# A change to a kernel

A Trainium2 kernel in Tile. Each change is traced through the code before it is run; then its result is given, and at the end why.

## The inputs

From the reference program:

~~~python
D_MODEL = 1024
BATCH = 1
SEQ = 256
DEPTH = 2
POOL_WIDTH = D_MODEL // 4
POOL_WINDOWS = (2, 4, 8, 16)
POOL_GROUPS = len(POOL_WINDOWS)
POOL_GROUP_DIM = POOL_WIDTH // POOL_GROUPS
CONV_WIDTH = D_MODEL // 4
CONV_K = 3
HEAD_DIM = 64
ATTN_HEADS = 8
ATTN_WIDTH = ATTN_HEADS * HEAD_DIM
ROPE_DIM = HEAD_DIM // 4
ROPE_THETA = 500000.0
MOBA_BLOCK = 256
MOBA_TOPK = 3
Q_CHUNK = 32
N_BRANCH = 3
IN_WIDTH = POOL_WIDTH + 3 * CONV_WIDTH + 3 * ATTN_WIDTH + N_BRANCH * D_MODEL
D_FF = -(-8 * D_MODEL // (3 * 256)) * 256
EPS = 1e-6
NEG = -1e30
POS_OFFSET_MAX = 1024
CHUNK = 64
Q_BLOCK = 128
MLA_HEADS = 8
DIFF_HEADS = 4
FOX_HEADS = 4
D_MIX = (MLA_HEADS + DIFF_HEADS + FOX_HEADS) * HEAD_DIM
MLA_Q_RANK = 384
MLA_KV_RANK = 256
MLA_NOPE = 64
MLA_ROPE = 32
MLA_V = HEAD_DIM
DIFF_QK = HEAD_DIM // 2
DIFF_V = HEAD_DIM
DIFF_ROT = DIFF_QK // 4
DIFF_W = DIFF_HEADS * HEAD_DIM
FOX_W = FOX_HEADS * HEAD_DIM
N_EXPERTS = 16
N_GROUPS = 4
GROUP_SIZE = N_EXPERTS // N_GROUPS
def setup_inputs(seed=0):
    out = dict(first_inputs(seed))
    for name, value in second_inputs(seed + 1).items():
        if name != "x":
            out[name + "_2"] = value
    return out
def setup_inputs(seed=0):
    import zlib
    import numpy as np
    out = dict(_drawn_inputs(seed))
    spreads = {}
    factors = {'q_norm_w': 4.896,
     'k_norm_w': 3.933,
     'mla_q_norm_g_2': 8.0,
     'mla_kv_norm_g_2': 6.269,
     'diff_lam_q1_2': 3.51,
     'diff_lam_k1_2': 6.007,
     'diff_subln_g_2': 2.831}
    for name, (base, spread) in spreads.items():
        noise = np.random.default_rng([zlib.crc32(name.encode()), seed]).standard_normal(out[name].shape)
        drawn = base * np.exp(spread * noise) if base else spread * noise
        out[name] = jnp.asarray(drawn.astype(out[name].dtype))
    for name, factor in factors.items():
        out[name] = (out[name] * factor).astype(out[name].dtype)
    return out
~~~

## The kernel

This version passes the check below. Parts that the changes do not touch are left out, as marked.

~~~python
import math
from contextlib import ExitStack
from itertools import chain
import numpy as np
import concourse.bass as bass
import concourse.tile as tile
from concourse import mybir
from concourse._compat import with_exitstack
F32 = mybir.dt.float32
F32R = mybir.dt.float32r
BF16 = mybir.dt.bfloat16
I32 = mybir.dt.int32
AF = mybir.ActivationFunctionType
OP = mybir.AluOpType
AX = mybir.AxisListType
PSUM = bass.MemoryType.PSUM
P = 128
T = 256
D = 1024
KD = D // P
L = 2
EPS = 1e-6
LN_EPS = 1e-5
ALPHA = (2 * L) ** 0.25
D_FF = 2816
NFF = D_FF // P
IN_W = 5632
IN2_W = 2212
N_EXP = 16
D_EXP = 512
SLOTS = 64
NPAIR = N_EXP // 2
CW = {}
# ... lines 34 to 38 left out
CONST_W = _o
CONST_KEEP = CW["causal"][0]
def const_array():
    c = np.zeros((P, CONST_W), np.float32)
    def put(name, v):
        o, w = CW[name]
        c[:, o:o + w] = v
# ... lines 46 to 64 left out
def kernel_body(ctx: ExitStack, tc: tile.TileContext, A, const, out):
    nc = tc.nc
    V, S, G, PE = nc.vector, nc.scalar, nc.gpsimd, nc.tensor
    ctx.enter_context(tc.manual_schedule(engines={mybir.EngineType.PE}))
    cst = ctx.enter_context(tc.tile_pool(name="cst", bufs=1))
    units = ctx.enter_context(tc.tile_pool(name="units", bufs=1))
    tmp = ctx.enter_context(tc.tile_pool(name="tmp", bufs=6))
    sml = ctx.enter_context(tc.tile_pool(name="sml", bufs=5))
    pmm = ctx.enter_context(tc.tile_pool(name="pmm", bufs=4, space=PSUM))
    pat = ctx.enter_context(tc.tile_pool(name="pat", bufs=4, space=PSUM))
    cnt = [0]
    def nm(s):
        cnt[0] += 1
        return f"{s}_{cnt[0]}"
    def t512(dt=F32):
        return tmp.tile([P, 512], dt, tag="t", name=nm("t"))
    def small(w):
        return sml.tile([P, w], F32, tag=f"s{w}", name=nm("s"))
    def mm_bank():
        return pmm.tile([P, 512], F32, tag="mm", name=nm("mm"))
    def at_bank():
        return pat.tile([P, 512], F32, tag="at", name=nm("at"))
    steps, posts = [], []
    def pump(n=1):
        while posts:
            posts.pop(0)()
        while n and steps:
            if next(steps[0], False) is False:
                steps.pop(0)
            else:
                n -= 1
    def behind(ins, gen):
        while True:
            with tc.issue_after(ins.ins):
                more = next(gen, False)
            if more is False:
                return
            yield
    def later(post):
        post()
        yield
    def finish():
        while posts or steps:
            pump()
    side = []
    def pace(*insts):
        while side:
            with ExitStack() as es:
                for inst in insts:
                    es.enter_context(tc.issue_after(inst.ins))
                if next(side[0], False) is not False:
                    return
            side.pop(0)
    def in_turn(*gens):
        gens = list(gens)
        while gens:
            for g in list(gens):
                if next(g, False) is False:
                    gens.remove(g)
                else:
                    yield
    def together(*gens):
        gens = list(gens)
        while gens:
            gens = [g for g in gens if next(g, False) is not False]
            if gens:
                yield
    U_STATE, U_NAT, U_HL, U_YHL, U_SPLIT, U_PROB = 0, 14, (1, 2), (3, 4), (5, 6, 7), (15, 16)
    RING_START = (17, 18, 19, 20, 21, 15, 16, 3, 4, 8, 10, 17, 18, 19, 20, 21)
    RING_ATT = (17, 18, 19, 20, 21)
    RING_FF = (17, 18, 19, 20, 21, 15, 16)
    U_ADA, U_ADA_FF = (11, 13), (3, 4)
    RING_MIX = (17, 18, 19, 20, 21)
    RING_MOE = (8, 10, 11, 0, 12, 13, 9, 17, 18, 19, 20, 21, 5, 6, 7, 3, 4)
    UNIT = {8: 2560}
    def unit(u, name, dt=F32):
        return units.tile([P, UNIT.get(u, 2048)], dt, tag=f"u{u}", name=nm(name))
    def carve(t):
        o = [0]
        def take(*shape):
            n = int(np.prod(shape))
            a = t[:, o[0]:o[0] + n]
            o[0] += n
            assert o[0] <= t.shape[1], (o[0], t.shape)
            if len(shape) == 2:
                a = a.rearrange("p (a b) -> p a b", a=shape[0])
            elif len(shape) == 3:
                a = a.rearrange("p (a b c) -> p a b c", a=shape[0], b=shape[1])
            return a
        return take
    class HL:
        def __init__(self, us, name):
            self.t = [unit(u, name, F32R).rearrange("p (k n) -> p k n", n=512)[:, 0:4] for u in us]
        def __getitem__(self, k):
            return self.t[k // 4][:, k % 4]
    ring = {"units": RING_ATT, "at": 0}
    ahead = {}
    def use_ring(us):
        ring["units"], ring["at"] = us, 0
    def oldest(us):
        n = ring["at"] % len(ring["units"])
        old = [u for u in ring["units"][n:] + ring["units"][:n] if u in us]
        return tuple(u for u in us if u not in old) + tuple(dict.fromkeys(old))
    def slot(name="raw"):
        u = ring["units"][ring["at"] % len(ring["units"])]
        ring["at"] += 1
        return unit(u, name)
    def raw(src, k, n, keep=False):
        key = (src.tensor.name, src.offset, str(src.ap))
        if key in ahead:
            return ahead.pop(key)
        v = slot()[:, :k * n].rearrange("p (k n) -> p k n", k=k)
        nc.sync.dma_start(v, src)
        if keep:
            ahead[key] = v
        return v
    def wview(w, l, r0, r1, c0, c1):
        return w[l, r0:r1, c0:c1].rearrange("(k p) n -> p k n", p=P)
    def k_chunks(w, l, K, c0, c1, keep=False):
        step = max(1, 2048 // (c1 - c0))
        return [(k0, raw(wview(w, l, k0 * P, min(K, k0 + step) * P, c0, c1), min(step, K - k0), c1 - c0, keep))
                for k0 in range(0, K, step)]
    def c_chunk(w, l, r0, r1, c):
        return raw(wview(w, l, r0, r1, c, c + 256), (r1 - r0) // P, 256)
    nsplit = [0]
    splits = list(U_SPLIT)
    def more_splits(us):
        n = nsplit[0] % len(splits)
        splits[:] = us + splits[n:] + splits[:n]
        nsplit[0] = 0
    def fewer_splits(us):
        n = nsplit[0] % len(splits)
        splits[:] = [u for u in splits[n:] + splits[:n] if u not in us]
        nsplit[0] = 0
    early, held = {}, []
    def split_early(src):
        early[src.tensor.name, src.offset, str(src.ap)] = split(src)
    def split(src):
        key = (src.tensor.name, src.offset, str(src.ap))
        if key in early:
            return early.pop(key)
        k, n = src.shape[1], src.shape[2]
        u = unit(splits[nsplit[0] % len(splits)], "split", F32R)
        nsplit[0] += 1
        h = u[:, :k * n].rearrange("p (k n) -> p k n", k=k)
        lo = u[:, 1024:1024 + k * n].rearrange("p (k n) -> p k n", k=k)
        with ExitStack() as es:
            if held:
                for inst in held.pop():
                    es.enter_context(tc.issue_after(inst.ins))
            S.copy(h, src)
            V.tensor_sub(lo, src, h)
        return h, lo
    def ws_tile(rawv, m, x, k0=0, ps=None, first=True, last=True):
        K = rawv.shape[1]
        h, lo = split(rawv[:, :, m * P:(m + 1) * P])
        if ps is None:
            ps = mm_bank()
        for k in range(K):
            PE.matmul(ps, h[:, k], x[k0 + k], start=first and k == 0, stop=False)
            PE.matmul(ps[:, :T], lo[:, k], x[k0 + k][:, :T], start=False, stop=last and k == K - 1)
        return ps
    def ws_tiles(tiles, x):
        sp = [split(r[:, :, m * P:(m + 1) * P]) for r, m in tiles]
        pss = [mm_bank() for _ in tiles]
        K = tiles[0][0].shape[1]
        for k in range(K):
            for ps, (h, lo) in zip(pss, sp):
                PE.matmul(ps, h[:, k], x[k], start=k == 0, stop=False)
                PE.matmul(ps[:, :T], lo[:, k], x[k][:, :T], start=False, stop=k == K - 1)
        return pss
    def fold(ps, dst):
        b = t512()
        return S.copy(b[:, :T], ps[:, T:]), V.tensor_add(dst, ps[:, :T], b[:, :T])
    def xs_part(ps, chunks, x, n, K, pumps=0):
        step = max(1, 1024 // n)
        for kc, v in chunks:
            for k0 in range(0, v.shape[1], step):
                kk = min(step, v.shape[1] - k0)
                h, lo = split(v[:, k0:k0 + kk])
                for i in range(2):
                    for j in range(kk):
# ... lines 247 to 252 left out
                        PE.matmul(ps[i][:, :n], xl, h[:, j], start=False, stop=z)
                    pump((pumps + i) // 2)
    def xs_gemm(chunks, x, n, pumps=0):
        ps = [mm_bank(), mm_bank()]
        xs_part(ps, chunks, x, n, chunks[-1][0] + chunks[-1][1].shape[1], pumps)
        return ps
    def to_hl(dst, src):
        S.copy(dst[:, :T], src)
        V.tensor_sub(dst[:, T:], src, dst[:, :T])
    con = cst.tile([P, CONST_KEEP], F32, name="con")
# ... lines 263 to 265 left out
    def C(name):
        o, w = CW[name]
        return con[:, o:o + w]
    ident = C("ident")
    cols = cst.tile([P, 2 * P], F32, name="cols")
    COL = {}
    row = [0]
    def stage_rows(eng, name, ap, n):
        r, m = row[0], ap.shape[0]
        for l in range(m // n):
            COL[f"{name}{l}"] = r + l * n
        eng.dma_start(stage[r // P][r % P:r % P + m, :], ap)
        row[0] = r + m
    def rows(ap):
        return ap.rearrange("l (k p) -> (l k) p", p=P)
# ... lines 281 to 288 left out
    posi = cst.tile([P, 2, 2], I32, name="posi")
# ... lines 290 to 292 left out
    def first_weights(k0):
        return [raw(wview(A["w_in"], 0, k0 * P, (k0 + 4) * P, 1024 + 512 * j, 1536 + 512 * j), 4, 512) for j in range(3)]
# ... lines 295 to 300 left out
    rbias = cst.tile([P, N_EXP], F32, name="rbias")
    fbias = cst.tile([P, L, 4], F32, name="fbias")
    rw = cst.tile([P, KD, N_EXP], F32, name="rw")
# ... lines 304 to 319 left out
    LN_NAMES = ["ln_in"] + [f"ln{j}_{l}" for j in (1, 2) for l in range(L)]
    NLR = 4 * len(LN_NAMES)
    LN_ROW = {}
# ... lines 323 to 346 left out
    pb = at_bank()
# ... lines 348 to 351 left out
    cs = cst.tile([P, KD], F32, name="cs")
    V.tensor_scalar_mul(cs, cact, 0.5)
    def mask_of(name):
        o = CW[name][0] - CONST_KEEP
        return masks[:, o:o + P]
    identb = cst.tile([P, P], BF16, name="identb")
    V.tensor_copy(identb, ident)
    causalb = cst.tile([P, P], BF16, name="causalb")
    V.tensor_copy(causalb, mask_of("causal"))
    chunkb = cst.tile([P, P], BF16, name="chunkb")
    V.tensor_copy(chunkb, mask_of("chunk"))
    beforeb = cst.tile([P, P], BF16, name="beforeb")
    V.tensor_copy(beforeb, mask_of("before"))
    ones = cst.tile([P, P], F32, name="ones")
    V.memset(ones, 1.0)
    onesb = cst.tile([P, P], BF16, name="onesb")
    V.memset(onesb, 1.0)
    epst = cst.tile([P, 3], F32, name="epst")
# ... lines 370 to 374 left out
        pb = at_bank()
# ... lines 376 to 379 left out
    def columns(i):
        pb = at_bank()
        PE.transpose(pb[:, :P], stage[i], ident)
        V.tensor_copy(cols[:, i * P:(i + 1) * P], pb[:, :P])
    columns(0)
    def col(name, i=0):
        return cols[:, COL[name] + i:COL[name] + i + 1]
    def colr(name, a, b):
        return cols[:, COL[name] + a:COL[name] + b]
    MAGIC_RSQRT = float(0x5f3759df - 2 ** 31)
    def rstd_small(dst, ms, scale, eps, w):
        v, t, y = small(w), small(w), small(w)
        ii = sml.tile([P, w], I32, tag=f"i{w}", name=nm("ii"))
        yi = sml.tile([P, w], I32, tag=f"i{w}", name=nm("yi"))
        V.tensor_scalar(v, ms, scale, eps, op0=OP.mult, op1=OP.add)
        V.tensor_scalar(ii, v.bitcast(I32), 1, None, op0=OP.logical_shift_right)
# ... lines 396 to 404 left out
    def warm(func, dep):
        S.activation(small(2)[:, 0:1], dep, func, scale=0.0, bias=epst[:, 1:2])
    def rstd_wide(ps, n):
        t = t512()
        y, z = t[:, :T], t[:, T:]
        S.activation(y, ps[:, :T], AF.Abs_reciprocal_sqrt, scale=1.0 / n, bias=epst[:, 0:1])
        V.scalar_tensor_tensor(z, ps[:, :T], n * EPS, y, op0=OP.add, op1=OP.mult)
        V.scalar_tensor_tensor(z, z, -0.5 / n, y, op0=OP.mult, op1=OP.mult)
        V.scalar_tensor_tensor(y, z, 1.5, y, op0=OP.add, op1=OP.mult)
        return y
# ... lines 415 to 429 left out
    def soft(ps, nh, scale, pt):
        mx, ng, sm, rs = small(4), small(4), small(4), small(4)
        V.reduce_max(mx[:, :nh], ps, axis=AX.X)
        V.tensor_scalar_mul(ng[:, :nh], mx[:, :nh], -scale)
        for h_ in range(nh):
            last_exp[0] = S.activation(pt[:, h_], ps[:, h_], AF.Exp, bias=ng[:, h_:h_ + 1], scale=scale, accum_out=sm[:, h_:h_ + 1])
        V.reciprocal(rs[:, :nh], sm[:, :nh])
        return rs
    def probs(sets, maskb, i, scale):
        n = P if i == 0 else T
        nh = len(sets[0][0])
        vs = [at_bank()[:, :nh * n].rearrange("p (h t) -> p h t", h=nh) for _ in sets]
        for a in range(nh):
            for v, (lhs, rhs, _) in zip(vs, sets):
                PE.matmul(v[:, a], lhs[a][:, i * P:(i + 1) * P], rhs[a][:, :n], start=True, stop=False)
            for v in vs:
                PE.matmul(v[:, a, n - P:], identb, maskb, start=False, stop=True)
        return [soft(v, nh, scale, pt) for v, (_, _, pt) in zip(vs, sets)]
    nprob = [0]
    def prob_unit():
        nprob[0] += 1
        return prob_views(unit(U_PROB[(nprob[0] - 1) % 2], "prob"))
    def prob_views(u):
        return u[:, 0:512].rearrange("p (h t) -> p h t", h=4), u[:, 512:1536].rearrange("p (h t) -> p h t", h=4)
    def attend(sets, ps, maskb, scale, E):
        rs = probs([(lhs, rhs, p[0]) for (lhs, rhs), p in zip(sets, ps)], maskb, 0, scale)
        for (p0, _), r in zip(ps, rs):
# ... lines 457 to 467 left out
        def product(heads, pts, evict):
            po = at_bank()
            for h, (v, _, _) in enumerate(heads):
                PE.matmul(po[64 * h:64 * h + 64, :T], v[:, 0], pts[h][:, :T], start=True, stop=False)
            for h, (v, _, _) in enumerate(heads):
                PE.matmul(po[64 * h:64 * h + 64, P:T], v[:, 1], pts[h][:, T:T + P], start=False, stop=True)
            evict(po)
# ... lines 475 to 491 left out
    NF = 28
    rsin = cst.tile([P, 2, NF], F32, name="rsin")
    rcos = cst.tile([P, 2, NF], F32, name="rcos")
# ... lines 495 to 515 left out
    lamt = cst.tile([P, L], F32, name="lamt")
    subc = cst.tile([P, L], F32, name="subc")
    rwg = cst.tile([P, L, KD, N_EXP], F32, name="rwg")
    rwb = cst.tile([P, L, N_EXP], F32, name="rwb")
    rws = cst.tile([P, L, N_EXP], F32, name="rws")
    lnrow = cst.tile([64, 512], F32R, name="lnrow")
    lnsel = cst.tile([64, NLR], F32R, name="lnsel")
# ... lines 523 to 547 left out
    mod = cst.tile([P, L, 48], F32, name="mod")
    def ada_out(l, j, ps):
        m = t512()[:, :P]
        V.tensor_copy(m, ps[:, :P])
        def post():
            PE.transpose(ps[:, P:T], m, ident)
            V.tensor_add(mod[:, l, 4 * j:4 * j + 4], ps[:, P:T:32], colr(f"b_ada{l}", 4 * j, 4 * j + 4))
        posts.append(post)
    def ada_pe(l, j, ch):
        ps = at_bank()
        for k0, r in ch:
            for k in range(k0, k0 + r.shape[1]):
                for q in range(4):
                    PE.matmul(ps[32 * q:32 * q + 32, :P], cs[:, k:k + 1].to_broadcast([P, 32]), r[:, k - k0, q * P:(q + 1) * P], start=k == 0, stop=k == KD - 1)
        ada_out(l, j, ps)
    def ada_side(l, us, jobs, gp=False):
        loads = {}
        def load(n, h_):
            if n < len(jobs):
                j = jobs[n][0]
                v = unit(us[h_], "ada").rearrange("p (k n) -> p k n", k=4)
                nc.gpsimd.dma_start(v, wview(A["w_ada"], l, 512 * h_, 512 * h_ + 512, 512 * j, 512 * j + 512))
                loads[n, h_] = v
# ... lines 571 to 597 left out
    def ada_end(l, j, acc):
        ps = at_bank()
        for q in range(4):
            PE.matmul(ps[32 * q:32 * q + 32, :P], ones[:, 0:32], acc[:, q * P:(q + 1) * P], start=True, stop=True)
        ada_out(l, j, ps)
    def modc(l, which, k):
        return mod[:, l, 8 * which + k:8 * which + k + 1]
    scw = cst.tile([P, 2 * L, KD], F32, name="scw")
    def norm_scale(acc=None):
        ps = at_bank()
        if acc is not None:
            PE.matmul(ps[:, :T], ones, acc, start=True, stop=False)
        for k in range(KD) if acc is None else (KD - 2, KD - 1):
            sq = t512()
            S.activation(sq[:, :T], xT[:, k], AF.Square)
            PE.matmul(ps[:, :T], ones, sq[:, :T], start=k == 0, stop=k == KD - 1)
        return rstd_wide(ps, D)
    def modulate(hl, l, which, wname, y, ks):
        sc_i, sh_i = (1, 0) if which == 0 else (4, 3)
        sw = scw[:, 2 * l + which]
        a, b = ks[0], ks[-1] + 1
        V.scalar_tensor_tensor(sw[:, a:b], mod[:, l, 8 * sc_i + a:8 * sc_i + b], 1.0, colr(f"{wname}{l}", a, b), op0=OP.add, op1=OP.mult)
        for k in ks:
            u = t512()
            sh = modc(l, sh_i, k)
            V.scalar_tensor_tensor(u[:, :T], xT[:, k], sw[:, k:k + 1], y, op0=OP.mult, op1=OP.mult)
            S.activation(hl[k][:, :T], u[:, :T], AF.Identity, bias=sh)
            V.scalar_tensor_tensor(hl[k][:, T:], u[:, :T], sh, hl[k][:, :T], op0=OP.add, op1=OP.subtract)
    def norm_T(l, which, wname, acc, fill):
        chunks = [k_chunks(A["w_ada"], l, KD, 512 * j, 512 * j + 512) for j in fill]
        need = 2 if which else 1
        ada_pe(l, fill[0], chunks[0])
        while len(posts) > 1:
            posts.pop(0)()
        y = norm_scale(acc)
        for j, ch in zip(fill[1:], chunks[1:]):
            ada_pe(l, j, ch)
            posts.pop(0)()
            need -= 1
            if need == 0:
                hl = HL(U_HL, "hl")
                modulate(hl, l, which, wname, y, range(KD))
        steps.append(later(posts.pop(0)))
        return hl
    st = [None]
    bs = [None]
    def stats(q, i=None, src=None, new=True, n=2):
        w = D // n
        if q == 0 and not i and new:
            bs[0] = small(64)[:, :12 * n].rearrange("p (i c) -> p i c", i=2)
        for i in range(2) if i is None else (i,):
            V.bn_stats(bs[0][:, i, 6 * q:6 * q + 6], src[i] if src else st[0][:, i, w * q:w * q + w])
    last_mv = [None]
    def norm_params():
        mv = last_mv[0] = small(4).rearrange("p (a b) -> p a b", a=2)
        for i in range(2):
            V.bn_aggr(mv[:, i], bs[0][:, i])
        y, h, z, rs, nb = small(2), small(2), small(2), small(2), small(2)
        S.activation(y, mv[:, :, 1], AF.Abs_reciprocal_sqrt, bias=epst[:, 2:3])
        V.tensor_scalar(h, mv[:, :, 1], LN_EPS, -0.5, op0=OP.add, op1=OP.mult)
        for i in range(2):
            V.scalar_tensor_tensor(z[:, i:i + 1], y[:, i:i + 1], h[:, i:i + 1], y[:, i:i + 1], op0=OP.mult, op1=OP.mult)
        V.scalar_tensor_tensor(rs, z, 1.5, y, op0=OP.add, op1=OP.mult)
        V.scalar_tensor_tensor(nb, mv[:, :, 0], -1.0, rs, op0=OP.mult, op1=OP.mult)
        return rs, nb
    def normalise(rs, nb, src=None):
        t = st[0]
        for q in range(2):
            sl = slice(512 * q, 512 * q + 512)
            a, b = (src[0], src[1]) if src and q else (t[:, 0, sl], t[:, 1, sl])
            last = (S.activation(t[:, 0, sl], a, AF.Identity, bias=nb[:, 0:1], scale=rs[:, 0:1]),
                    V.tensor_scalar(t[:, 1, sl], b, rs[:, 1:2], nb[:, 1:2], op0=OP.mult, op1=OP.add))
        return last
    def gain_bank(lname, v, q, pb=None):
        pb = pb or at_bank()
        r_ = LN_ROW[lname, v] + q
        PE.matmul(pb, lnsel[:, r_:r_ + 1].to_broadcast([64, P]), lnrow, start=True, stop=True)
        return pb
    def gains(lname, banks=()):
        t = st[0]
        if banks:
            banks = [gain_bank(lname, v, 0, b) for v, b in enumerate(banks)]
            yield
        for q in range(2):
            g_, b_ = banks if banks and q == 0 else [gain_bank(lname, v, q) for v in range(2)]
            for i in range(2):
                s_ = t[:, i, 512 * q:512 * q + 512]
                V.scalar_tensor_tensor(s_, s_, ALPHA, g_, op0=OP.mult, op1=OP.mult)
                V.scalar_tensor_tensor(s_, b_, ALPHA, s_, op0=OP.mult, op1=OP.add)
            yield
    def transposed(evict, qs=range(4)):
        for q in qs:
            pb = at_bank()
            for j in range(2):
                for i in range(2):
                    PE.transpose(pb[:, j * T + i * P:j * T + (i + 1) * P], st[0][:, i, (2 * q + j) * P:(2 * q + j + 1) * P], ident)
            evict(q, pb)
    def natural(q):
# ... lines 696 to 699 left out
        for i in range(2):
            pb = at_bank()
            for j in range(4):
                PE.transpose(pb[:, j * P:(j + 1) * P], xT[:, 4 * q + j, i * P:(i + 1) * P], ident)
# ... lines 704 to 711 left out
    def block1(l, acc):
        W = A["w_in"]
# ... lines 714 to 725 left out
        def normed(j, ps):
            ss = small(16)
            for i in range(2):
                sq = t512()
                S.activation(sq, ps[i], AF.Square)
                V.reduce_sum(ss[:, 8 * i:8 * i + 8], sq.rearrange("p (h d) -> p h d", h=8), axis=AX.X)
            rs = small(16)
            rstd_small(rs, ss, 1.0 / 64, EPS, 16)
            for i in range(2):
                V.tensor_mul(qkn[j][:, i], ps[i].rearrange("p (h d) -> p h d", h=8),
                             rs[:, 8 * i:8 * i + 8, None].to_broadcast([P, 8, 64]))
                G.tensor_mul(qkn[j][:, i], qkn[j][:, i], qkw[:, j, None, :].to_broadcast([P, 8, 64]))
            rope(qkn[j], rcos[:, :, 0:8], rsin[:, :, 0:8], 8)
        if l == 0:
            hl = HL(U_HL, "hl")
            ada_pe(0, 0, ada_first[0])
            ada_pe(0, 2, ada_first[2])
            pump()
            w_first.append(first_weights(4))
            use_ring(RING_ATT[3:] + RING_ATT[:3])
            modulate(hl, 0, 0, "norm1_w", acc, range(4))
            pss = [[mm_bank(), mm_bank()], [mm_bank(), mm_bank()], None]
            for j in range(3):
                if j == 2:
                    pss[2] = [at_bank(), at_bank()]
                xs_part(pss[j], [(0, w_first[0][j])], hl, 512, KD, 1)
                if j < 2:
                    ada_pe(0, 1 + 2 * j, ada_first[1 + 2 * j])
            modulate(hl, 0, 0, "norm1_w", acc, range(4, 8))
            for j in range(3):
                xs_part(pss[j], [(4, w_first[1][j])], hl, 512, KD)
                if j < 2:
                    normed(j, pss[j])
            ps = pss[2]
        else:
            use_ring(oldest(RING_FF) + (3, 4) + 40 * RING_ATT)
# ... lines 762 to 774 left out
        def attention():
            for j in range(2):
                for pr in range(0, 4, 2):
                    pb = at_bank()
                    for a in range(2):
                        for i in range(2):
# ... lines 781 to 788 left out
            def evict(a):
                return lambda po: to_hl(yhl[4 + a], po[:, :T])
# ... lines 791 to 803 left out
        for c in range(4):
            r = c_chunk(W, l, 0, D, 256 * c)
            for m in range(2):
# ... lines 807 to 811 left out
                else:
                    done = fold(ps, (up[:, m, 16:], cu[:, m], bc[:, m])[c])
                pump(((2, 1, 1, 1), (0, 2, 0, 2))[l == 0][2 * c + m] if c < 2 else 1)
                if c == 3:
                    pace(*done)
            if l == 0 and c == 2:
                columns(1)
        def pool_conv():
            pooled = cu
            for m in range(2):
# ... lines 822 to 825 left out
                    nx = t512()
                    lo = 2 * w - 1
                    G.tensor_add(nx[:, lo:272], cur[:, lo:272], cur[:, lo - w:272 - w])
                    res.append(nx)
                    cur = nx
                    w *= 2
                u = up[:, m, 16:]
                head = small(16)
                for hh in range(2):
                    sl = slice(64 * hh, 64 * hh + 64)
                    src = res[(0 if m == 0 else 2) + hh]
                    V.scalar_tensor_tensor(pooled[sl, m], src[sl, 16:272], C("invw")[sl, m:m + 1], u[sl, :], op0=OP.mult, op1=OP.subtract)
                    V.tensor_mul(head[sl], src[sl, 16:32], C("invc")[sl, 16 * m:16 * m + 16])
                    V.tensor_sub(pooled[sl, m, 0:16], head[sl], u[sl, 0:16])
                yield
            for m in range(2):
                pb = at_bank()
                PE.matmul(pb[:, :T], pwt[:, m], pooled[:, m], start=True, stop=True)
                yp = col(f"pool_scale{l}", m)
                S.activation(yhl[m][:, :T], pb[:, :T], AF.Copy, scale=yp)
                V.scalar_tensor_tensor(yhl[m][:, T:], pb[:, :T], yp, yhl[m][:, :T], op0=OP.mult, op1=OP.subtract)
                cw = [col(f"conv_w{l}", 2 * j + m) for j in range(3)]
                a_ = t512()
                S.activation(a_[:, :T], zz[:, m, 0:T], AF.Copy, scale=cw[0])
                V.scalar_tensor_tensor(a_[:, :T], zz[:, m, 1:T + 1], cw[1], a_[:, :T], op0=OP.mult, op1=OP.add)
                yield
                V.scalar_tensor_tensor(a_[:, :T], zz[:, m, 2:T + 2], cw[2], a_[:, :T], op0=OP.mult, op1=OP.add)
                G.tensor_mul(a_[:, :T], a_[:, :T], bc[:, m])
                S.copy(yhl[2 + m][:, :T], a_[:, :T])
                G.tensor_sub(yhl[2 + m][:, T:], a_[:, :T], yhl[2 + m][:, :T])
                yield
        steps.append(pool_conv())
        for j in range(12):
            r = c_chunk(W, l, 0, D, 2560 + 256 * j)
            for m in range(2):
# ... lines 861 to 864 left out
                S.activation(gates[mm // 8][:, mm % 8], f[:, :T], AF.Tanh, scale=0.5)
                pump()
                pace(*done)
            if j == 3:
                finish()
                acc_g = carve(unit(12, "acc"))
                side[:] = [together(*side, ada_side(l, U_PROB, [(8, acc_g(512), 1), (9, acc_g(512), 2)], True))]
            if l == 0 and j == 4:
                params = load_parameters(carve(unit(14, "par")))
# ... lines 874 to 876 left out
        for m in range(KD):
# ... lines 878 to 893 left out
            E = G if m < KD - 2 else V
            E.tensor_add(t0[:, :T], t0[:, :T], t0[:, T:])
            E.tensor_add(t0[:, :T], t0[:, :T], t1[:, :T])
            done = (S.activation(mhl[m][:, :T], t0[:, :T], AF.Copy, scale=0.5),
                    V.scalar_tensor_tensor(mhl[m][:, T:], t0[:, :T], 0.5, mhl[m][:, :T], op0=OP.mult, op1=OP.subtract))
            pump()
            pace(*done)
        while side:
            pace()
        finish()
        sqs = acc_g(T)
        def residual(ps, gi, m, squares=True):
            gc = modc(l, gi, m)
            b = t512()
# ... lines 908 to 922 left out
        for j in range(4):
            r = wo[j] if j < 2 else c_chunk(A["w_out"], l, 0, D, 256 * j)
            for m in range(2):
                residual(early_.pop(0) if early_ else ws_tile(r, m, mhl), 2, 2 * j + m)
        fewer_splits([11, 13])
        wg = [c_chunk(A[w_], l, 0, D, 0) for w_ in ("w_gate", "w_up")]
# ... lines 929 to 935 left out
        for j in range(11):
            rg, ru = wg if j == 0 else [c_chunk(A[w_], l, 0, D, 256 * j) for w_ in ("w_gate", "w_up")]
            early_ = ws_tiles(first, h2) if j == 0 else None
            for m in range(2):
# ... lines 940 to 949 left out
                V.scalar_tensor_tensor(ahl[k][:, T:], u_[:, :T], 0.5, ahl[k][:, :T], op0=OP.mult, op1=OP.subtract)
                pump()
                pace(*done)
        fewer_splits([14])
# ... lines 954 to 957 left out
        for j in range(4):
            banks = [mm_bank() for _ in range(2)]
            for q, (k0, k1) in enumerate(((0, 8), (8, 16), (16, 22))):
                r = c_chunk(A["w_down"], l, k0 * P, k1 * P, 256 * j)
                for m in range(2):
                    ws_tile(r, m, ahl, k0=k0, ps=banks[m], first=q == 0, last=q == 2)
                    pump()
                    pace(*done)
            for m in range(2):
                done = residual(banks[m], 5, 2 * j + m, l + 1 < L)
            if l == L - 1 and j % 2:
                steps.append(natural(j // 2))
        while side:
            pace()
        while steps:
            pump()
        return sqs
    rotary_tables()
# ... lines 976 to 978 left out
    def mixer_first(l):
        use_ring(oldest(RING_MIX)[:2])
        return k_chunks(A["w_in_2"], l, KD, 0, 384, keep=True)
    def mixer_ahead(l):
        use_ring(tuple(u for u in RING_MIX if u not in ring["units"]) + ring["units"])
        k_chunks(A["w_in_2"], l, KD, 384, 672, keep=True)
        k_chunks(A["mla_w_uq_2"], l, 3, 0, 384, keep=True)
    def hidden_T(l):
        hT = unit(U_PROB[1], "hT").rearrange("p (k t) -> p k t", k=KD)
        lg = [mm_bank(), mm_bank()]
        def ev(q, pb):
            S.copy(hT[:, 2 * q:2 * q + 2].rearrange("p k t -> p (k t)"), pb)
        def logits(ks):
            for k in ks:
                for i in range(2):
                    PE.matmul(lg[i][:, 0:N_EXP], hT[:, k, i * P:(i + 1) * P], rwg[:, l, k], start=k == 0, stop=k == KD - 1)
# ... lines 995 to 1000 left out
    def mixer(l):
        W = A["w_in_2"]
        gn = "ln_in" if l == 0 else "ln2"
        hl = HL(U_HL, "hl")
        def ev(q, pb):
            for j in range(2):
                k = 2 * q + j
                src = pb[:, j * T:(j + 1) * T]
                g_, b_ = col(f"{gn}_g0", k), col(f"{gn}_b0", k)
                S.activation(hl[k][:, :T], src, AF.Identity, scale=g_, bias=b_)
                u = t512()
                V.tensor_scalar(u[:, :T], src, g_, b_, op0=OP.mult, op1=OP.add)
                (G if j else V).tensor_sub(hl[k][:, T:], u[:, :T], hl[k][:, :T])
# ... lines 1014 to 1023 left out
        QK = [carve(unit(u, "QK")) for u in (12, 13)]
        QT, KT = [], []
# ... lines 1026 to 1030 left out
        def rank_in(ps, n, dst, kt, gname):
# ... lines 1032 to 1044 left out
            rs = sml.tile([P, 2], F32, tag="rank", name=nm("rank"))
            rstd_small(rs, ss, 1.0 / w, EPS, 2)
            def turn():
                for k in range(kt):
                    pb = at_bank()
                    for i in range(2):
                        PE.transpose(pb[:, i * P:(i + 1) * P], nat[i][:, k * P:(k + 1) * P], ident)
                    g_ = col(f"{gname}{l}", k)
                    S.activation(dst[k][:, :T], pb[:, :T], AF.Copy, scale=g_)
                    V.scalar_tensor_tensor(dst[k][:, T:], pb[:, :T], g_, dst[k][:, :T], op0=OP.mult, op1=OP.subtract)
                    yield
# ... lines 1056 to 1073 left out
        def key_rotary():
            pk = at_bank()
            for i in range(2):
                PE.matmul(pk[64:96, i * P:(i + 1) * P], krn[:, i], ident, start=True, stop=True)
            for g in range(2):
                V.tensor_copy(KT[g][64:96], pk[64:96, None, :T].to_broadcast([32, 4, T]))
            yield
        def mla_turn(g):
            for a in range(0, 4, 2):
                for d_, w_, src in ((QT[g], 96, lambda i, h_: qv[:, i, h_]), (KT[g], 64, lambda i, h_: kvv[:, i, h_, 0:64])):
                    pb = at_bank()
                    for b in range(2):
                        for i in range(2):
                            o = b * T + i * P
                            PE.transpose(pb[:w_, o:o + P], src(i, 4 * g + a + b), ident)
                    (S.copy if w_ == 96 else V.tensor_copy)(d_[:w_, a:a + 2].rearrange("p a t -> p (a t)"), pb[:w_])
                    yield
        def mla_probs(g, box):
            box.append(prob_unit())
            yield from attend([([QT[g][:96, a] for a in range(4)], [KT[g][:96, a] for a in range(4)])], box, chunkb, 96 ** -0.5, (V, V))
        def mla_out(g, box):
            def evict(pr):
                return lambda po: to_hl(ohl[2 * g + pr], po[:, :T])
            p0, p1 = box[0]
            yield from pv_T([([(kvv[:, :, 4 * g + a, 64:128], p0[:, a], p1[:, a]) for a in (2 * pr, 2 * pr + 1)], evict(pr))
                             for pr in range(2)])
        dqT, dkT = QT[0][:, 0:2], KT[0][:, 0:2]
        pd, last_prob = {}, []
        def diff_turn():
            for d_, o_ in ((dqT, 0), (dkT, 256)):
                pb = at_bank()
                for b in range(2):
                    for i in range(2):
                        PE.transpose(pb[:, b * T + i * P:b * T + (i + 1) * P], dqk[:, i, o_ + b * P:o_ + (b + 1) * P], ident)
                V.tensor_copy(d_.rearrange("p a t -> p (a t)"), pb)
                yield
# ... lines 1110 to 1126 left out
        def diff_out():
            got = []
            def evict(po):
                o = t512()
                S.copy(o[:, :T], po[:, :T])
                S.activation(o[:, T:], po[:, :T], AF.Square)
                got.append(o)
            def scaled(pr):
                pm = at_bank()
                PE.matmul(pm[:, :T], C("blk"), got[pr][:, T:], start=True, stop=True)
                y = rstd_wide(pm, 64)
                o_ = got[pr]
                V.scalar_tensor_tensor(o_[:, :T], o_[:, :T], subc[:, l:l + 1], y, op0=OP.mult, op1=OP.mult)
                to_hl(ohl[4 + pr], o_[:, :T])
# ... lines 1141 to 1166 left out
        def decay_sums(lf):
            pc = at_bank()
            PE.matmul(pc[:, 0:4], C("upto"), lf[:, 0], start=True, stop=True)
            PE.matmul(pc[:, 4:8], ones, lf[:, 0], start=True, stop=False)
            PE.matmul(pc[:, 4:8], C("upto"), lf[:, 1], start=False, stop=True)
            pcv = pc[:, 0:8].rearrange("p (a h) -> p a h", a=2)
            V.tensor_scalar_mul(faq[:, :, :, 64], pcv, 8.0)
            V.tensor_scalar_mul(fak[:, :, :, 65], pcv, -8.0)
            yield
        def fox_turn():
            for a in range(0, 4, 2):
                for d_, s_ in ((QT[1], faq), (KT[1], fak)):
                    pb = at_bank()
                    for b in range(2):
                        for i in range(2):
                            PE.transpose(pb[:66, b * T + i * P:b * T + (i + 1) * P], s_[:, i, a + b], ident)
                    (V.tensor_copy if d_ is KT[1] else S.copy)(d_[:66, a:a + 2].rearrange("p a t -> p (a t)"), pb[:66])
                    yield
        def fox_probs(box):
            box.append(prob_views(unit(10, "prob")))
            yield from attend([([QT[1][:66, a] for a in range(4)], [KT[1][:66, a] for a in range(4)])], box, causalb, 0.125, (V, V))
        def fox_out(box):
            def evict(pr):
                return lambda po: to_hl(ohl[6 + pr], po[:, :T])
            p0, p1 = box[0]
            yield from pv_T([([(fv[:, :, 64 * a:64 * a + 64], p0[:, a], p1[:, a]) for a in (2 * pr, 2 * pr + 1)], evict(pr))
                             for pr in range(2)])
# ... lines 1194 to 1217 left out
        def out(k2, j, pumps=0):
            v = wo[k2 // 2][j][1]
            xs_part(po[j], [(2 * k2, v[:, 2 * (k2 % 2):2 * (k2 % 2) + 2])], ohl, 512, KD, pumps)
        def add_out(j):
            for i in range(2):
                t = st[0][:, i, 512 * j:512 * j + 512]
                last = V.tensor_add(t, t, po[j][i])
            with tc.issue_after(last.ins):
                stats(j)
# ... lines 1227 to 1244 left out
    def moe(l, turn):
        use_ring(RING_MOE + (U_PROB[0],) + 12 * RING_MOE)
        lg = next(turn)
        hn = [unit(u, "hn", F32R).rearrange("p (a d) -> p a d", a=2) for u in U_HL]
        y = st[0]
        def r3(dt=F32):
            return small(32).rearrange("p (a e) -> p a e", a=2)
        rs, nb = norm_params()
        warm(AF.Tanh, rs[:, 0:1])
        sc, bi, c1 = r3(), r3(), r3()
        for i in range(2):
            V.scalar_tensor_tensor(c1[:, i], rws[:, l], nb[:, i:i + 1], rwb[:, l], op0=OP.mult, op1=OP.add)
        for i in range(2):
            V.scalar_tensor_tensor(sc[:, i], lg[i][:, 0:N_EXP], rs[:, i:i + 1], c1[:, i], op0=OP.mult, op1=OP.add)
        done = S.activation(sc, sc, AF.Tanh, scale=0.5)
        V.tensor_scalar(sc, sc, 1.0, 0.5, op0=OP.add, op1=OP.mult)
        V.tensor_add(bi, sc, rbias[:, None, :].to_broadcast([P, 2, N_EXP]))
        with tc.issue_after(done.ins):
            for q in range(2):
                sl = slice(512 * q, 512 * q + 512)
                for i in range(2):
                    S.activation(y[:, i, sl], y[:, i, sl], AF.Identity, bias=nb[:, i:i + 1], scale=rs[:, i:i + 1])
                for i in range(2):
                    S.copy(hn[0][:, i, sl], y[:, i, sl])
                    if q == 0:
                        G.tensor_sub(hn[1][:, i, sl], y[:, i, sl], hn[0][:, i, sl])
        b4 = bi.rearrange("p a (g j) -> p (a g) j", g=4)
        pairs = small(64)[:, :48].rearrange("p (g j) -> p g j", j=6)
        V.tensor_add(pairs[:, :, 0:3], b4[:, :, 0:3], b4[:, :, 1:4])
        V.tensor_add(pairs[:, :, 3:5], b4[:, :, 0:2], b4[:, :, 2:4])
        V.tensor_add(pairs[:, :, 5:6], b4[:, :, 0:1], b4[:, :, 3:4])
        gs, key, ing, mx = [small(8).rearrange("p (a g) -> p a g", a=2) for _ in range(4)]
        v = t512().rearrange("p (c g k j) -> p c g k j", c=4, g=8, k=4)
        other, own = b4[:, :, None, :].to_broadcast([P, 8, 4, 4]), b4[:, :, :, None].to_broadcast([P, 8, 4, 4])
        earlier = C("earlier")[:, None, :].to_broadcast([P, 8, 16])
        k3 = lambda c: v[:, c].rearrange("p g k j -> p g (k j)")
        rank = r3().rearrange("p a (g j) -> p (a g) j", g=4)
        V.reduce_max(gs.rearrange("p a g -> p (a g)"), pairs, axis=AX.X)
        V.tensor_tensor(v[:, 0], other, own, op=OP.is_gt)
        V.reduce_max(mx[:, :, 0], gs, axis=AX.X)
        V.tensor_tensor(v[:, 1], other, own, op=OP.is_equal)
        for i in range(2):
            V.scalar_tensor_tensor(key[:, i], gs[:, i], mx[:, i, 0:1], C("gkey"), op0=OP.is_ge, op1=OP.mult)
        V.tensor_mul(k3(1), k3(1), earlier)
        V.reduce_max(mx[:, :, 1], key, axis=AX.X)
        V.tensor_add(k3(0), k3(0), k3(1))
        V.tensor_tensor(ing, key, mx[:, :, 1:2].to_broadcast([P, 2, 4]), op=OP.is_equal)
        V.reduce_sum(rank, v[:, 0], axis=AX.X)
        ing4 = ing.rearrange("p a g -> p (a g)")[:, :, None].to_broadcast([P, 8, 4])
        mb = sml.tile([P, 2, N_EXP], BF16, tag="mb", name=nm("mb"), bufs=1)
        mask = sml.tile([P, 2, N_EXP], F32, tag="mask", name=nm("mask"), bufs=1)
        for m_ in (mb, mask):
            V.scalar_tensor_tensor(m_.rearrange("p a (g j) -> p (a g) j", g=4), rank, 1.5, ing4, op0=OP.is_lt, op1=OP.mult)
        gained = gains(f"ln1_{l}", [mm_bank(), mm_bank()])
        next(gained)
        pp = at_bank()
        PE.matmul(pp[:, 0:16], beforeb, mb[:, 0], start=True, stop=True)
        PE.matmul(pp[:, 16:32], onesb, mb[:, 0], start=True, stop=False)
        PE.matmul(pp[:, 16:32], beforeb, mb[:, 1], start=False, stop=True)
        PE.matmul(pp[:, 32:48], onesb, mb[:, 0], start=True, stop=False)
        PE.matmul(pp[:, 32:48], onesb, mb[:, 1], start=False, stop=True)
        pos = sml.tile([P, 2, N_EXP], F32, tag="pos", name=nm("pos"), bufs=1)
        V.scalar_tensor_tensor(pos, pp[:, 0:32].rearrange("p (a e) -> p a e", a=2), 1.0, mask, op0=OP.add, op1=OP.mult)
        def one_hot(g, pos):
            oh = sml.tile([P, 2, 4 * SLOTS], F32R, tag="oh", name=nm("oh"), bufs=2)
            for i in range(2):
                V.tensor_tensor(oh[:, i].rearrange("p (e s) -> p e s", e=4),
                                pos[:, i, 4 * g:4 * g + 4, None].to_broadcast([P, 4, SLOTS]),
                                C("count")[:, None, :].to_broadcast([P, 4, SLOTS]), op=OP.is_equal)
            return oh
        def gather(g, oh):
            xg = unit(U_PROB[(g + 1) % 2], "xg").rearrange("p (k s) -> p k s", k=KD)
            return xg, gather_steps(xg, oh)
        def gather_steps(xg, oh):
            for k in range(KD):
                ps = at_bank()
                n = 0
                for q in range(2):
                    for i in range(2):
                        PE.matmul(ps[:, :4 * SLOTS], hn[q][:, i, k * P:(k + 1) * P], oh[:, i], start=n == 0, stop=n == 3)
                        n += 1
                S.activation(xg[:, k], ps[:, :4 * SLOTS], AF.Identity, scale=col(f"ln1_g{l}", k), bias=col(f"ln1_b{l}", k))
                yield
        oh = one_hot(0, pos)
        for i in range(2):
            last = V.tensor_sub(hn[1][:, i, 512:], y[:, i, 512:], hn[0][:, i, 512:])
        xg, more = gather(0, oh)
        for _ in range(2):
            next(more)
        with tc.issue_after(last.ins):
            gate = sml.tile([P, 2, N_EXP], F32, tag="gate", name=nm("gate"), bufs=1)
            V.tensor_mul(gate, sc, mask)
            den = small(4)
            V.reduce_sum(den[:, 0:2], gate, axis=AX.X)
            V.reciprocal(den[:, 2:4], den[:, 0:2])
            V.tensor_mul(gate, gate, den[:, 2:4, None].to_broadcast([P, 2, N_EXP]))
            mx = small(4)
            V.reduce_max(mx[:, 0:1], pp[:, 32:48], axis=AX.X)
            V.tensor_scalar(mx[:, 1:4], C("count")[:, 0:3], 64.0, 0.5, op0=OP.mult, op1=OP.add)
            V.tensor_tensor(mx[:, 1:4], mx[:, 0:1].to_broadcast([P, 3]), mx[:, 1:4], op=OP.is_gt)
            V.reduce_sum(mx[:, 0:1], mx[:, 1:4], axis=AX.X)
            nri = sml.tile([P, 1], I32, tag="nri", name=nm("nri"), bufs=1)
            V.tensor_scalar_add(nri, mx[:, 0:1], 1.0)
            pos2 = sml.tile([P, 2, N_EXP], F32, tag="pos2", name=nm("pos2"), bufs=1)
            V.tensor_copy(pos2, pos)
        steps.append(behind(last, gained))
        def proj(ps, lhs, ws, nk, mid=None, more=()):
            for k in range(nk):
                if mid and k == 1:
                    mid()
                for b in range(2):
                    PE.matmul(ps[64 * b:64 * b + 64, :], lhs(k, b), ws[k][b], start=k == 0, stop=k == nk - 1)
                if k % 2:
                    for _ in range(2):
                        next(iter(more), None)
        def combine_T(p, oh):
            go = t512()
            o = (p % 2) * P
            for i in range(2):
                V.tensor_tensor(go[:, i * P:(i + 1) * P].rearrange("p (e s) -> p e s", e=2),
                                oh.bitcast(F32)[:, i, o:o + P].rearrange("p (e s) -> p e s", e=2),
                                gate[:, i, 2 * p:2 * p + 2, None].to_broadcast([P, 2, SLOTS]), op=OP.mult)
            pb = at_bank()
            for i in range(2):
                PE.transpose(pb[:, i * P:(i + 1) * P], go[:, i * P:(i + 1) * P], ident)
            V.tensor_copy(go[:, T:], pb[:, :T])
            return go[:, T:]
        def pair(p, xg, more, oh, wg, wu, wd, done=None):
            def xs(k, b):
                o = ((2 * p + b) % 4) * SLOTS
                return xg[:, k, o:o + SLOTS]
# ... lines 1376 to 1379 left out
            if done:
                pump(2)
            proj(pu, xs, wu, KD)
            th, a = t512(), t512()
            S.activation(th, pg, AF.Tanh, scale=0.5)
            V.scalar_tensor_tensor(th, th, 1.0, pg, op0=OP.add, op1=OP.mult)
            V.scalar_tensor_tensor(a, th, 0.5, pu, op0=OP.mult, op1=OP.mult)
            pump()
            pb = at_bank()
            for j in range(4):
                PE.transpose(pb[:, j * P:(j + 1) * P], a[:, j * P:(j + 1) * P], ident)
            aT = t512()
            S.copy(aT, pb)
            if done:
                warm(AF.Abs_reciprocal_sqrt, aT[:, 0:1])
            pump()
            if not done:
                got = combine_T(p, oh)
            n = len(wd)
            w = D // n
            yos = []
            def combine():
                for q, yo in enumerate(yos):
                    for i in range(2):
                        pc = at_bank()
                        PE.matmul(pc[:, :w], got[:, i * P:(i + 1) * P], yo, start=True, stop=True)
                        ys = y[:, i, w * q:w * q + w]
                        V.tensor_add(ys, ys, pc[:, :w])
                        if done:
                            done(q, i, n=n)
                    yield
# ... lines 1411 to 1424 left out
            def piece(name, k0, nk, c0, nc_):
                v = slot()[:, :2 * nk * nc_].rearrange("p (b k n) -> p b k n", b=2, k=nk)
                for b in range(2):
                    nc.sync.dma_start(v[:, b], wview(A[name][l], 2 * p + b, k0 * P, (k0 + nk) * P, c0, c0 + nc_))
                return v
# ... lines 1430 to 1474 left out
    split_early(first[0][1][:, 0:2])
    normalise(*norm_params(), st.pop())
    for l in range(L):
        moe(l, mixer(l))
# ... lines 1479 to 1491 left out
    for q in range(2):
        sl = slice(512 * q, 512 * q + 512)
        for i in range(2):
            t = st[0][:, i, sl]
            if (q, i) == (0, 1):
                continue
# ... lines 1498 to 1501 left out
_INS = ['x', 'c', 'positions', 'norm1_w', 'norm2_w', 'w_ada', 'b_ada', 'w_in', 'pool_w', 'pool_scale', 'conv_w',
# ... lines 1503 to 1507 left out
def kernel(**inputs):
# ... lines 1509 to 1512 left out
    for name in _INS:
        a = np.ascontiguousarray(inputs[name])
        arrays[f"in_{name}_dram"] = a
        aps[name] = nc.dram_tensor(f"in_{name}_dram", a.shape, mybir.dt.from_np(a.dtype), kind="ExternalInput").ap()
    c = const_array()
    arrays["in_const_dram"] = c
    const = nc.dram_tensor("in_const_dram", c.shape, F32, kind="ExternalInput").ap()
    out = nc.dram_tensor("out_0_dram", (1, T, D), F32, kind="ExternalOutput").ap()
# ... lines 1521 to 1525 left out
~~~

## The check

Each version is built for the chip and then run in the instruction-level simulator with its race detector on. The run must end, and the outputs must be finite and agree with the reference within bounds. A version can fail by a data race, a semaphore race, a deadlock, NaN or inf, wrong values, a read of memory that it has not written, or a refusal by the build. The simulator fills memory that was never written with NaN and refuses most reads of bytes that still belong to an earlier tile. Tile gives a tile its slot at its first write; tiles of one tag take their slots in the order in which the code first writes them, while other ready work may be reordered; a deadlock over slots is found when the kernel is built. The race detector takes semaphore waits and drains, with what follows from them, as order. Queue order serves between TensorE's matmuls and transposes, except in the row-tile case below; on another engine it does not order a compute instruction's write after an earlier compute instruction's read, whatever the distance. It also counts as data races, when nothing orders them, two engines on one PSUM bank and 32-partition quadrant, reads included; two matmuls from different row tiles of one tiling mode into one bank and quadrant; and two Pool instructions in which different Q7 cores both read or both write the same 16 partitions, the cores being counted from each operand's start partition. A wait on an engine's compute instruction covers its earlier compute instructions. Most reads of SBUF or PSUM bytes last written under another tensor's name are refused, padding included.

## Change 1, to the kernel above

~~~diff
--- before.py
+++ after.py
@@ -85,9 +85,11 @@
     def at_bank():
         return pat.tile([P, 512], F32, tag="at", name=nm("at"))
     steps, posts = [], []
+    aged = [0]
     def pump(n=1):
-        while posts:
+        for _ in range(min(aged[0], len(posts))):
             posts.pop(0)()
+        aged[0] = len(posts)
         while n and steps:
             if next(steps[0], False) is False:
                 steps.pop(0)
@@ -106,6 +108,10 @@
     def finish():
         while posts or steps:
             pump()
+    def busy(n, w=512):
+        pb = at_bank()
+        for _ in range(n):
+            PE.matmul(pb[:, :w], onesb, onesb[:, None, :].to_broadcast([P, w // P, P]), start=True, stop=True)
     side = []
     def pace(*insts):
         while side:
@@ -740,9 +746,11 @@
             hl = HL(U_HL, "hl")
             ada_pe(0, 0, ada_first[0])
             ada_pe(0, 2, ada_first[2])
-            pump()
+            while posts:
+                posts.pop(0)()
             w_first.append(first_weights(4))
             use_ring(RING_ATT[3:] + RING_ATT[:3])
+            busy(12)
             modulate(hl, 0, 0, "norm1_w", acc, range(4))
             pss = [[mm_bank(), mm_bank()], [mm_bank(), mm_bank()], None]
             for j in range(3):
@@ -838,6 +846,7 @@
                     V.tensor_mul(head[sl], src[sl, 16:32], C("invc")[sl, 16 * m:16 * m + 16])
                     V.tensor_sub(pooled[sl, m, 0:16], head[sl], u[sl, 0:16])
                 yield
+            yield
             for m in range(2):
                 pb = at_bank()
                 PE.matmul(pb[:, :T], pwt[:, m], pooled[:, m], start=True, stop=True)
@@ -1266,8 +1275,6 @@
                     S.activation(y[:, i, sl], y[:, i, sl], AF.Identity, bias=nb[:, i:i + 1], scale=rs[:, i:i + 1])
                 for i in range(2):
                     S.copy(hn[0][:, i, sl], y[:, i, sl])
-                    if q == 0:
-                        G.tensor_sub(hn[1][:, i, sl], y[:, i, sl], hn[0][:, i, sl])
         b4 = bi.rearrange("p a (g j) -> p (a g) j", g=4)
         pairs = small(64)[:, :48].rearrange("p (g j) -> p g j", j=6)
         V.tensor_add(pairs[:, :, 0:3], b4[:, :, 0:3], b4[:, :, 1:4])
@@ -1295,8 +1302,10 @@
         mask = sml.tile([P, 2, N_EXP], F32, tag="mask", name=nm("mask"), bufs=1)
         for m_ in (mb, mask):
             V.scalar_tensor_tensor(m_.rearrange("p a (g j) -> p (a g) j", g=4), rank, 1.5, ing4, op0=OP.is_lt, op1=OP.mult)
+        V.tensor_sub(hn[1][:, 0, 0:512], y[:, 0, 0:512], hn[0][:, 0, 0:512])
         gained = gains(f"ln1_{l}", [mm_bank(), mm_bank()])
         next(gained)
+        busy(12)
         pp = at_bank()
         PE.matmul(pp[:, 0:16], beforeb, mb[:, 0], start=True, stop=True)
         PE.matmul(pp[:, 16:32], onesb, mb[:, 0], start=True, stop=False)
@@ -1326,6 +1335,7 @@
                 S.activation(xg[:, k], ps[:, :4 * SLOTS], AF.Identity, scale=col(f"ln1_g{l}", k), bias=col(f"ln1_b{l}", k))
                 yield
         oh = one_hot(0, pos)
+        V.tensor_sub(hn[1][:, 1, 0:512], y[:, 1, 0:512], hn[0][:, 1, 0:512])
         for i in range(2):
             last = V.tensor_sub(hn[1][:, i, 512:], y[:, i, 512:], hn[0][:, i, 512:])
         xg, more = gather(0, oh)
~~~

### Trace

1. The hunks in order.
   - `pump`: a new list `aged`. Only posts already present at the previous pump are popped, and `aged[0]` is then set to the remaining length.
   - New helper `busy(n, w)`: one `at` bank and n matmuls of bf16 `onesb` into it, each `start=True, stop=True`.
   - `block1`, l == 0: `pump()` becomes a drain of `posts` only, and `busy(12)` precedes `modulate`.
   - `pool_conv`: one extra bare `yield` between its two loops.
   - `moe`: the G subtraction for q == 0 goes. Two V subtractions replace it, for i = 0 after the mask and for i = 1 after `one_hot`. `busy(12)` stands before `pp`.

2. `pump` by hand. Before, every pump emptied `posts`. Now take aged = 0 and one post appended by `ada_out`: the first pump pops min(0,1) = 0 and sets aged = 1, and the second pops it. Can `aged` be stale, since `posts.pop(0)()` also runs in `norm_T` and in the new drain? If it is too large, `min(aged[0], len(posts))` caps it, so no pop from an empty list occurs. A fresh post may then run one pump early, which is the old behaviour.

3. Does `finish` still end? `while posts or steps: pump()` with one fresh post: the first pass sets aged = 1, the second pops it, and the third test is false. A post appended by a step within pump is counted next time. It ends.

4. Is a post ever needed before it now runs? A post holds `PE.transpose(ps[:, P:T], m, ident)` and the write of `mod[:, l, 4*j:4*j+4]`. Two resources are held longer: the at bank `ps` and the t tile `m`.
   For the bank: `pat` has 4 bufs and PE is under manual schedule, so its order is code order. If four further `at_bank()` tiles were first written between `ada_out` and its post, and the other three slots could not come free before the post, the last would need the slot of `ps`, whose last reader comes after a later PE instruction. That would be a cycle.

5. Take the l == 0 start first. `ada_pe(0,0)` and `ada_pe(0,2)` leave two posts, and the drain pops both. Then `busy(12)` takes one at bank. `modulate` over ks 0..3 with which 0 uses shift columns k = 0..3 (j = 0) and scale 8+k (j = 2); both are written by the drained posts. The old `pump()` would also have advanced one entry of `steps`, if it held any. Whether `steps` holds anything there is in a left-out line, or nothing.

6. The loop over j follows: `xs_part(pss[j], ..., hl, 512, KD, 1)`, with step = 2 and v.shape[1] = 4, so k0 = 0, 2. Each k0 calls `pump((pumps+i)//2)` for i = 0, 1, if the indentation in the partly hidden lines is as it appears. That is four pumps per call, two of n = 0 and two of n = 1.
   - j = 0: there are no posts, so aged = 0. Then `ada_pe(0,1)` appends one post.
   - j = 1: the first pump ages it and the second pops it. Between them come no at banks from `xs_part`. Steps may run in the n = 1 pump, but the pop precedes the steps inside pump. Then `ada_pe(0,3)` appends another.
   - j = 2: `pss[2] = [at_bank(), at_bank()]`. In order, the at tiles are the bank of `ada_pe(0,3)`, then two for pss[2]. Three are live, with the post popped at the second pump.

   Even with pumps indented one level out (one pump per k0), two pumps per call still pop it by the end.

7. `modulate(..., range(4, 8))` then needs `mod` columns 4..7 (j = 1) and 12..15 (j = 3). Are both posts done? The post of j = 1 ran in xs_part j = 1. The post of j = 3 is appended after xs_part(1) and popped at the second pump of xs_part(2). With four chunks of k there are two k0 rounds and at least two pumps, so it is done before `modulate`. The program order also records the read after the write.

   Is there a count in which a single pump occurs in that call? `step = max(1, 1024 // 512)` = 2 and `v.shape[1]` = 4 give two rounds, so the pump at `pump((pumps + i) // 2)` runs at least twice. The dependency holds.

8. Steps during that stretch. Before, the explicit `pump()` would have advanced one step at l == 0, if `steps` held any. `pump(n)` with steps empty only pops aged posts and ages the rest. A step's at-bank use between a post's creation and its pop is limited to one pump's steps, n being 0, 1 or 2 in the loops. `c_chunk` pumps at l == 0 are (0, 2, 0, 2). A step such as a `mla_turn` or `attend` turn takes one or two at banks.

9. Now `ada_end`/`ada_out` from `ada_side`, through `pace`. `ada_end` appends a post inside `pace`, after a `pump()`. The next `pump` ages it and then advances a step; the one after pops it. So one or two steps now run between, where none did. How many at tiles does a step first write? `attend`'s `probs` takes `[at_bank() ... for _ in sets]`, which is as many as there are sets; `pool_conv` takes one per yield; `pv_T`'s `product` takes one. `probs` with two sets takes two. Parts of `attend` and `attention` are left out, so the largest count per step cannot be read.

   From the printed lines a cycle needs the fourth next at tile before the post. The post's bank plus three others fit. With pumps of n = 2 on alternate trips, two steps of two tiles would reach four. If the other three slots cannot come free before the post, tile four needs the slot of `ps`, whose release needs the post's `V.tensor_add`, behind the post's transpose, which follows in PE order. That is the risk. `ada_side` at l == 0 in the c loop is started by a left-out line, so it cannot be decided there. From j == 3 on, `pump()` has n = 1.

10. The moe stage and mixer also use `pump`, but `while posts` there involves only posts from ada. At the end of `block1`, `while steps: pump()` may end with posts left. Would a fresh post be lost? `side` is drained by `while side: pace()`, then `while steps: pump()`. With `steps` empty, posts from the last `pace` were unpopped before as well. A post appended one pump earlier is newly left over.
    At l == L-1, `natural` steps exist, taking two at banks per turn. The posts' jobs concern ada of the next layer or columns used later. The first drain, `while side: pace()` then `finish()`, still empties everything for 8 and 9. The jobs of the FF phase are in left-out lines. At l = 0, `norm_T(1, ...)` does `while len(posts) > 1: posts.pop(0)()` after `ada_pe`, popping oldest first, so a left-over post would run before `norm_scale`. Its ps bank would have waited across the mixer only if pumps there did not pop it, and they do.

11. `norm_T` itself: `ada_pe(fill[0])` makes a post and `posts.pop(0)()` runs explicitly, never through pump. At the end, `steps.append(later(posts.pop(0)))`. Unchanged.

12. `busy`. The destination `pb[:, :512]` is fp32, one 2 KiB bank. Moving is `onesb[:, None, :].to_broadcast([P, 4, P])`, 512 columns; the stationary `onesb` is [P, P]; both are bf16, set by `V.memset(onesb, 1.0)` before `block1`. The output is 2-D [P, 512] against a 3-D [P, 4, P]: is that shape mismatch refused? The free counts agree at 512. The passing code gives `to_broadcast` operands to matmul as stationary with matching 2-D shapes, and no printed matmul shows a 3-D moving against a 2-D output, so the builder's answer rests on element count. The Trainium skill allows later dims as free element steps. The tile is written and never read; the release follows its writers, all on PE.

13. `busy` slots at l == 0: the bank is written after the drain's posts, with 0 and 2's banks released by V adds. The next at tiles are `ada_pe(0,1)`, `ada_pe(0,3)` and pss[2]×2. Tile five reuses the busy slot, freed by PE matmuls already past. In moe, `busy` comes after `next(gained)`, whose banks are mm, and before `pp`. `pp` is held until `V.reduce_max(mx..., pp[:, 32:48])`, inside `issue_after(last)`. Two gather steps use two at tiles, so the four slots are busy, pp, g0, g1. The following gather tile takes the busy slot, which is free.

14. The moved subtractions. The reads are `y[:, i, 0:512]` and `hn[0][:, i, 0:512]`. Who next writes y? `gains` for q == 0 does `s_ = t[:, i, 0:512]` in place. Its first `next(gained)` only fills the banks and yields, and the rest is `steps.append(behind(last, gained))`. Both subtractions stand before `behind` in code, so y is still the normalised value. hn[1] q == 0 is written before `gather(0, oh)`, which reads it. V reads fp32 and F32R in SBUF and writes F32R, the same form as the q == 1 line. G no longer touches hn[1].

15. V order around them: the i = 0 subtraction waits for S's copies. S's y and hn work depends on `nb`, `rs` and `issue_after(done)`, none of which waits on V's later mask, so no ring closes.

16. The `pool_conv` yield: `pooled`, `zz` and `bc` persist as units. One extra pump is needed; `finish()` at j == 3 exhausts it. By hand, the two loops give 2+1+4 yields, and j = 0..3 offers 8 pumps. `res` t tiles are read before the yield.

17. Weighing: the subtractions, `busy` and the first drain close. The riskiest new access is the delayed post's at bank in `pump`. It is closed in the printed stretches by `for _ in range(min(aged[0], len(posts)))`, which pops before steps one pump later, usually with n = 1. Step 9 keeps some doubt for hidden attention turns, and step 12 a little for the operand shape. The forecast is a pass.

Verdict before the run: it passes the check (chance of passing: 75 in 100).

### Result

The version passed the check. It also gave the right result on a Trainium2 chip.

## Why change 1 passed

A near version read memory that it had not written, or went out of bounds:

~~~text
RuntimeError: Attempt to read data for sbuf tensor mod_177 (id: 47) accessed memory that's uninitialized
~~~

From that version to this one:

~~~diff
--- before.py
+++ after.py
@@ -747,5 +747,6 @@
             ada_pe(0, 0, ada_first[0])
             ada_pe(0, 2, ada_first[2])
-            pump()
+            while posts:
+                posts.pop(0)()
             w_first.append(first_weights(4))
             use_ring(RING_ATT[3:] + RING_ATT[:3])
~~~

The riskiest place is `modulate(hl, 0, 0, "norm1_w", acc, range(4))` in `block1` at l == 0. It reads columns 0..3 and 8..11 of `mod`. Only the posts of `ada_pe(0, 0, ...)` and `ada_pe(0, 2, ...)` write these, in `V.tensor_add(mod[:, l, 4 * j:4 * j + 4], ...)`.

The new `pump` pops `min(aged[0], len(posts))` posts. With `aged[0]` at 0, one `pump()` right after the two `ada_pe` calls pops none and only sets `aged[0]` to 2. The drain `while posts: posts.pop(0)()` runs both posts first, so `modulate` is traced after the writes.

The near version differs only by keeping `pump()` there. Its run stopped on an uninitialised read of `mod_177`, which is what the delayed posts predict. That this `modulate` call is the reader is likely, since the message names the tensor but not the instruction.

In the kernel before the change, `pump()` emptied `posts` at once, which protected the same line. The later halves are safe too: the post for j = 1 runs in the second `xs_part`, and the post for j = 3 runs in the third, before `modulate(..., range(4, 8))`.

The deciding rule is the message's refusal of an unwritten read; the order comes from the code.

The trace in hindsight. Step 5 decided it: the drain pops both posts before `modulate` reads columns 0..3 and 8..11. Step 7 closed the later columns the same way. One detail of step 9 is loose: `pool_conv` does not take one `at` bank per yield. Its first loop and the bare `yield` take none, and its second loop takes one per m, over two yields; the slip only overcounts.

Step 17 ranked the delayed post's bank highest, while the near version's run shows the early read of `mod` to be the place that breaks.

The result settles for this build the doubts of steps 9 and 12: no slot cycle was found, and the 3-D moving operand of `busy` against a 2-D output was accepted. Steps 9 and 10 rested partly on left-out lines (`ada_side`, `attend`, `attention`, `natural`), and step 6 on the printed indentation in `xs_part`.

To carry over. When a change makes a queue of deferred writes run later, find each call that relied on the old immediate flush, and check that the deferred write to every column read next still comes before that read.
